# Hybrid mLSTM and state-space layer step with gated convolutional feed-forward

A Trainium2 kernel in Tile, and a series of changes to it. Each change is traced through the code, then its result is given.

`Stream` loads raw weight tiles by DMA and splits each piece into `hi` and `lo` parts, and `run_groups` forms every output tile in a PSUM bank from three matmuls per k slice: high by high, high by low and low by high. The opening transposes `x_prompt` and `x_sample` on TensorE into `XH` and `XL`, which hold 16 feature blocks of 320 token columns, 256 prompt and 64 sample. Generator tasks carry the recurrent states, norms and convolutions between groups; named flags decide where their code is emitted, and tile dependencies order the engines. Tags such as `act`, `bk`, `rx`, `c` and `rows` have a fixed number of slots, taken in first-write order. The feed-forward runs in three column ranges, and a tail after `tasks.drain()` applies the second layer norm and stores `y_prompt` and `y_sample`.

## The inputs

The reference program's inputs, by name, type and shape:

~~~text
x_prompt: float32 [1, 256, 2048]
x_sample: float32 [8, 8, 2048]
state_mlstm_C: float32 [1, 8, 4, 256, 256]
state_mlstm_n: float32 [1, 8, 4, 256]
state_mlstm_m: float32 [1, 8, 4]
state_ssm: float32 [1, 8, 16, 64, 128]
state_ssm_conv: float32 [1, 8, 3, 1536]
state_ffn_conv: float32 [1, 8, 2, 11008]
w_in: float32 [1, 2048, 6680]
mlstm_b_i: float32 [1, 4]
mlstm_b_f: float32 [1, 4]
mlstm_norm_w: float32 [1, 1024]
ssm_conv_w: float32 [1, 4, 1536]
ssm_conv_b: float32 [1, 1536]
ssm_dt_bias: float32 [1, 16]
ssm_A_log: float32 [1, 16]
ssm_D: float32 [1, 16]
ssm_norm_w: float32 [1, 1024]
w_out: float32 [1, 2048, 2048]
ln1_g: float32 [1, 2048]
ln1_b: float32 [1, 2048]
ffn_w_up: float32 [1, 2048, 11008]
ffn_conv_w: float32 [1, 3, 11008]
ffn_conv_b: float32 [1, 11008]
ffn_w_down: float32 [1, 5504, 2048]
ln2_g: float32 [1, 2048]
ln2_b: float32 [1, 2048]
~~~

## The kernel

This version passes the check below. Parts that the changes do not touch are left out, as marked.

~~~python
from contextlib import ExitStack
import concourse.bass as bass
import concourse.tile as tile
from concourse import mybir
F32 = mybir.dt.float32
F32R = mybir.dt.float32r
I32 = mybir.dt.int32
AF = mybir.ActivationFunctionType
ALU = mybir.AluOpType
AX = mybir.AxisListType
NT = 320
D = 2048
ALPHA = 2.0 ** 0.25
LN_EPS = 1e-5
GN_EPS = 1e-6
BIG = 1e30
class Stream:
    RB, HB = 4, 5
    def __init__(self, nc, pool):
        self.nc, self.pool = nc, pool
        self.raws, self.qs = [], []
        self.rt, self.left, self.got = {}, {}, {}
        self.live = self.nr = self.nq = 0
        self.foreign = set()
    def add(self, src):
        self.raws.append(src)
        self.left[len(self.raws) - 1] = 0
        return len(self.raws) - 1
# ... lines 29 to 32 left out
    def load(self, upto=None, own=()):
        own = list(own)
        while self.nr < len(self.raws) and (own or self.live < self.RB):
            if upto is not None and self.nr >= upto:
                return
            src = self.raws[self.nr]
            if own:
                t = own.pop(0)
                self.foreign.add(self.nr)
            else:
                t = self.pool.tile([128, 1024], F32, name=f"raw{self.nr}", tag="raw", bufs=self.RB)
                self.live += 1
            t = t[:, 0:src.shape[1] * src.shape[2]].rearrange("p (k m) -> p k m", m=src.shape[2])
            m = src.shape[2]
            step = m if self.nr else 128
            for c in range(0, m, step):
                self.nc.sync.dma_start(t[:, :, c:c + step], src[:, :, c:c + step])
            self.rt[self.nr] = t
            self.nr += 1
    def split_to(self, q):
        nc = self.nc
        while self.nq <= min(q, len(self.qs) - 1):
            self.load()
            r, k0, nk, c0 = self.qs[self.nq]
            hi = self.pool.tile([128, 4, 128], F32R, name=f"hi{self.nq}", tag="hi", bufs=self.HB)
            lo = self.pool.tile([128, 4, 128], F32R, name=f"lo{self.nq}", tag="lo", bufs=self.HB)
            h, l = hi[:, 0:nk, :], lo[:, 0:nk, :]
            src = self.rt[r][:, k0:k0 + nk, c0:c0 + 128]
            nc.scalar.activation(h, src, AF.Copy)
            nc.vector.tensor_tensor(l, src, h.bitcast(F32), ALU.subtract)
            self.got[self.nq] = (hi, lo)
            self.nq += 1
            self.left[r] -= 1
            if self.left[r] == 0:
                del self.rt[r]
                if r not in self.foreign:
                    self.live -= 1
        self.load()
    def get(self, q):
        self.split_to(q + self.HB - 1 if q else 0)
        return self.got.pop(q)
class Unit:
    def __init__(self, key, nk):
        self.key, self.nk = key, nk
        self.q = []
def plan(st, groups, weights, nk=16):
    res = []
    for grp in groups:
# ... lines 81 to 93 left out
    def __init__(self):
        self.run = []
        self.clk = 0.0
    def add(self, g, front=False):
        self.run.insert(0 if front else len(self.run), [self.clk, g])
    def start(self, g):
        r = next(g)
        self.run.insert(0, [self.clk + {None: 2500, "w": 0}.get(r, r), g])
# ... lines 102 to 123 left out
    def drain(self):
        while self.run:
            if not self.step():
                later = [e[0] for e in self.run if e[0] > self.clk]
                if not later:
                    raise RuntimeError("a background task waits for ever")
                self.clk = min(later)
def hybrid_step(tc, I, O):
    with ExitStack() as ctx, tc.manual_schedule():
        _hybrid_step(ctx, tc, I, O)
def _hybrid_step(ctx, tc, I, O):
    nc = tc.nc
    V, A, G = nc.vector, nc.scalar, nc.gpsimd
    dma, gdma = nc.sync.dma_start, nc.gpsimd.dma_start
    PSUM = bass.MemoryType.PSUM
    uid = [0]
    flags = set()
    def nm(s):
        uid[0] += 1
        return f"{s}_{uid[0]}"
    def f32(ap):
        return ap.bitcast(F32)
    def blk(ap, start, stride, n):
        return ap[:, start:start + stride * n].rearrange("p (b c) -> p b c", c=stride)
    def by(ap, c):
        return ap.rearrange("p (b c) -> p b c", c=c)
    def pcopy(out, in_):
        G.tensor_scalar(out, in_, 1.0, 0.0, ALU.mult, ALU.add)
    def bcl(ap, n):
        return ap.unsqueeze(len(ap.shape)).broadcast_to(list(ap.shape) + [n])
    cp = ctx.enter_context(tc.tile_pool(name="cp", bufs=1))
    wp = ctx.enter_context(tc.tile_pool(name="wp", bufs=1))
    actp = ctx.enter_context(tc.tile_pool(name="actp", bufs=1))
    pp = ctx.enter_context(tc.tile_pool(name="pp", bufs=1, space=PSUM))
    dp = ctx.enter_context(tc.tile_pool(name="dp", bufs=1, space=bass.MemoryType.DRAM))
    def bank():
        return pp.tile([128, 512], F32, name=nm("bk"), tag="bk", bufs=8)
    class Halves:
        def __init__(self, name, w=NT, pool=actp, tag="act", bufs=4):
            self.make = lambda h: pool.tile([128, 8 * w], F32R, name=nm(name), tag=tag, bufs=bufs).rearrange(
# ... lines 164 to 174 left out
    def mm(out, lhsT, rhs, start, stop):
        n = 1
        for x in rhs.shape[1:]:
            n *= x
        tasks.clk += max(0.424 * n, 92) if rhs.dtype == F32R else max(1.69 * n, 200)
        nc.tensor.matmul(out, lhsT=lhsT, rhs=rhs, start=start, stop=stop)
    def transpose(out, in_):
        p = in_.shape[0]
        b = in_.base_partition()
        tasks.clk += 108
        nc.tensor.transpose(out, in_, ident[b:b + p, b:b + p])
    def ensure(name):
        while name not in flags:
            if not tasks.step():
                tasks.clk += 500
    def wait(*names):
        while not all(n in flags for n in names):
            yield "w"
    TS = (slice(0, 128), slice(128, 256), slice(192, NT))
    ident = cp.tile([128, 128], F32, name="ident")
    ones = cp.tile([128, 128], F32, name="ones")
    cols = cp.tile([128, 108], F32, name="cols")
    C_G1, C_B1, C_NM, C_NS, C_CW, C_CB = 0, 16, 32, 40, 48, 96
    def col(i):
        return cols[:, i:i + 1]
    def run_groups(groups, mvh, mvl, kmap, done, budget, before=None, n=NT, mark=None, each=None):
        for us in groups:
            for o in us:
                o.ps = bank()
            for s in range(4):
                for o in us:
                    q, k0, nk = o.q[s]
                    if before is not None:
                        before(us.index(o), s)
                    hi, lo = st.get(q)
                    for kk in range(nk):
                        k = k0 + kk
                        if each is not None:
                            each(us.index(o), s, kk)
                        xh, xl = mvh(kmap(k))[:, 0:n], mvl(kmap(k))[:, 0:n]
                        ps = o.ps[:, 0:n]
                        mm(ps, hi[:, kk, :], xh, k == 0, False)
                        mm(ps, hi[:, kk, :], xl, False, False)
                        mm(ps, lo[:, kk, :], xh, False, k == o.nk - 1)
                    if s == 3:
                        done(o.key, o.ps)
                    if mark and o is groups[-1][-1]:
                        flags.add((mark, s))
                    tasks.pump(budget)
            before = each = None
    def ktiles(w, k, n, c, m):
        return w[128 * k:128 * (k + n), c:c + m].rearrange("(k p) m -> p k m", p=128)
    def rsqrt(pool, x, eps, shape, step=0):
        i = pool.tile(shape, I32, name=nm("rsi"))
        y = pool.tile(shape, F32, name=nm("rsy"))
        u = pool.tile(shape, F32, name=nm("rsu"))
        V.tensor_scalar(x, x, eps, None, ALU.add)
        V.tensor_scalar(i, x.bitcast(I32), 1, None, ALU.logical_shift_right)
        V.tensor_scalar(y.bitcast(I32), i, -1, 0x5F3759DF, ALU.mult, ALU.add)
        for _ in range(3):
            V.tensor_tensor(u, y, y, ALU.mult)
            V.scalar_tensor_tensor(u, u, -0.5, x, ALU.mult, ALU.mult)
            V.scalar_tensor_tensor(y, u, 1.5, y, ALU.add, ALU.mult)
            yield step
        return y
# ... lines 240 to 255 left out
    def tile_of(pool, sizes):
        def make(tag, shape, dt=F32):
# ... lines 258 to 262 left out
            t = pool.tile([128, size], dt, name=nm(tag), tag=tag, bufs=n)
# ... lines 264 to 273 left out
    def in_weights(u, k, n, m):
        base = {"q": 0, "k": 1024, "v": 2048, "o": 3072, "z": 4104, "x": 5128}[u[0]]
        return ktiles(w_in, k, n, base + 128 * u[1], m)
    def out_k(k):
        return (k + 8) % 16
    def pairs(us):
        return [us[i:i + 2] for i in range(0, len(us), 2)]
    in_units = [("x", i) for i in (8, 9, 10, 11, 0, 1, 2, 3, 4, 5, 6, 7)]
    in_units += [(n, i) for n in "qkvzo" for i in range(8)]
    in_groups = plan(st, [in_units[0:4]] + pairs(in_units[4:]), in_weights)
    ms = list(range(16))
    first4 = [ms[0:4]] + pairs(ms[4:])
    out_groups = plan(st, first4, lambda u, k, n, m: ktiles(I["w_out"][0], out_k(k), n, 128 * u, m))
    cuts = [0, 14, 28, 43]
    ffn_groups = []
    for j in range(3):
        k0, k1 = cuts[j], cuts[j + 1]
        ups = [[i + 43 * s for i in p] for p in pairs(list(range(k0, k1))) for s in (0, 1)]
        if j == 0:
            ups[0:2] = [ups[0] + ups[1]]
        ug = plan(st, ups, lambda u, k, n, m: ktiles(I["ffn_w_up"][0], k, n, 128 * u, m))
        dg = plan(st, first4 if j < 2 else first4[:-1] + [[14], [15]],
                  lambda u, k, n, m: ktiles(I["ffn_w_down"][0], k0 + k, n, 128 * u, m), k1 - k0)
        ffn_groups.append((ug, dg))
    mctx = ctx.enter_context(ExitStack())
    mp = mctx.enter_context(tc.tile_pool(name="mp", bufs=1))
    mt = tile_of(mp, {"T12": (1, 3096), "T10": (3, 2560), "T4": (12, 1032), "T2": (12, 516), "T1": (6, 128)})
    def sm(shape, dt=F32, name="sm"):
        return mp.tile(shape, dt, name=nm(name))
    XH, XL = Halves("XH"), Halves("XL")
    xT = dp.tile([128, 16, NT], F32, name="xT")
    box = {}
    G.memset(ones, 1.0)
    warm = bank()
    for _ in range(13):
        mm(warm[:, 0:128], ones, ones, True, True)
    def x_load(c):
        t = mt("T4", [128, 2, 512])
        src = I["x_prompt"][0, :, 512 * c:512 * c + 512].rearrange("(i p) f -> p i f", p=128)
        if c:
            dma(t, src)
        else:
            dma(t[:, :, 0:256], src[:, :, 0:256])
            nc.scalar.dma_start(ident, I["c_ident"])
        box["x", c] = t
    def x_transpose(c, kks=range(4)):
        t = box["x", c]
        if kks[-1] == 3:
            flags.add(("xt", c))
            del box["x", c]
        for kk in kks:
            k = 4 * c + kk
            ps = bank()
            for i in range(2):
                transpose(ps[:, 128 * i:128 * i + 128], t[:, i, 128 * kk:128 * kk + 128])
            if k % 2 == 0:
                transpose(ps[:, 256:384], xs_in[:, 64 * k:64 * k + 128])
                parts = [(slice(0, NT), ps[:, 0:NT])]
                box["xs"] = ps
            else:
                parts = [(slice(0, 256), ps[:, 0:256]), (slice(256, NT), box.pop("xs")[:, NT:384])]
            for o, src in parts:
                A.activation(XH(k)[:, o], src, AF.Copy)
            for o, src in parts:
                V.tensor_tensor(XL(k)[:, o], src, f32(XH(k))[:, o], ALU.subtract)
    def keep_x():
        pg = bank()
        for c in range(4):
            yield from wait(("xt", c))
            yield 1000 if c else 11500
            ts = []
            for k in (4 * c, 4 * c + 2):
                t = mt("T4", [128, 2, NT])
                G.tensor_tensor(t, f32(XH(k, 2)), f32(XL(k, 2)), ALU.add)
                ts.append(t)
            yield 4000
            for kk in range(4):
                mm(pg[32 * kk:32 * kk + 32, 0:NT], gw[:, 4 * c + kk, :], ts[kk // 2][:, kk % 2, :], c == 0, c == 3)
            tasks.clk -= 3 * 541
            for k, t in zip((4 * c, 4 * c + 2), ts):
                dma(xT[:, k:k + 2, :], t)
        yield from gate_task(pg)
    xs_in = mt("T10", [128, 1024])
    xs_src = I["x_sample"].rearrange("b t (j e f) -> e (b t) j f", e=2, f=128)
    def xs_load(eng, a, b):
        for e in range(2):
            eng.dma_start(xs_in[64 * e:64 * e + 64, 128 * a:128 * b].rearrange("p (j f) -> p j f", f=128), xs_src[e][:, a:b, :])
    x_load(0)
    xs_load(nc.scalar, 0, 2)
    own = [mt("T4", [128, 1024]) for _ in range(4)]
    st.load(1, own[0:1])
    dma(box["x", 0][:, :, 256:512], I["x_prompt"][0, :, 256:512].rearrange("(i p) f -> p i f", p=128))
    st.load(2, own[1:2])
    xs_load(nc.sync, 2, 4)
    x_load(1)
    st.load(3, own[2:3])
    xs_load(nc.sync, 4, 8)
    st.load(4, own[3:4])
    x_load(2)
    st.load(6)
    x_load(3)
    st.load(8)
    gw = mt("T2", [128, 16, 32])
    G.memset(gw[:, :, 24:32], 0.0)
    w = w_in.rearrange("(k p) m -> p k m", p=128)
    dma(gw[:, :, 0:8], w[:, :, 4096:4104])
    dma(gw[:, :, 8:24], w[:, :, 6664:6680])
    gbias = sm([128, 24], name="gbias")
    alog = sm([128, 16], name="alog")
# ... lines 383 to 390 left out
    def swapped(out, in_):
        for e in range(2):
            gdma(out[64 * e:64 * e + 64], in_[64 - 64 * e:128 - 64 * e])
# ... lines 394 to 436 left out
    d_m = dp.tile([4, NT], F32, name="d_m")
    d_w = dp.tile([4, 72], F32, name="d_w")
    d_b = dp.tile([16, NT], F32, name="d_b")
    d_s = dp.tile([16, 72], F32, name="d_s")
# ... lines 441 to 556 left out
    XS = mt("T10", [128, 8, NT])
# ... lines 558 to 599 left out
    def ssd_cb():
        yield from wait("gates", *[("x", i) for i in range(8, 12)])
        yield
        B, C = box["B"], box["C"]
# ... lines 604 to 625 left out
    def ssd_bc():
        yield from wait("gates", *[("x", i) for i in range(8, 12)])
        B, C = box["B"], box["C"]
# ... lines 629 to 700 left out
    def gather(out, y):
        for c in range(4):
            gdma(out[8 * c:8 * c + 8], y[32 * c:32 * c + 8])
# ... lines 704 to 707 left out
        def load(b):
            t = mt("T4", [128, 8, 128])
            dma(t, s_src[b].rearrange("(j q) n -> q j n", q=128))
            tiles[b] = t
# ... lines 712 to 768 left out
        def load(j):
            t = mt("T4", [128, 2, NT])
            dma(t, d_b[2 * j:2 * j + 2].unsqueeze(0).broadcast_to([128, 2, NT]))
            bcr[j] = t
# ... lines 773 to 788 left out
        def make2(j):
            for w in made[j][0]:
                V.tensor_tensor(w, w, cbm[j // 4], ALU.mult)
# ... lines 792 to 885 left out
    def v_task(i, ps):
# ... lines 887 to 889 left out
        if i == 0:
            yield from wait("ssd")
            VT = mt("T12", [128, 3, 4, 258])
# ... lines 893 to 896 left out
            flags.add("VT")
        yield from wait("VT")
        VT = box["VT"]
        pt = bank()
# ... lines 901 to 908 left out
    def ml_setup():
# ... lines 910 to 919 left out
        wb = sm([128, 4, 72], name="wb")
        dma(wb, d_w.unsqueeze(0).broadcast_to([128, 4, 72]))
        box["mbig"], box["wb"] = mbig, wb
        box["qz"] = [mt("T2", [128, 2, 8, 32]) for _ in range(2)]
# ... lines 924 to 927 left out
    def ml_scores():
        yield from wait("setup")
        for h in range(4):
            yield from wait(("q", 2 * h + 1), ("k", 2 * h + 1))
            Q, K = box["Q"], box["K"]
            if h > 1:
                yield from wait(("pv", h - 2))
            Mb = mt("T2", [128, NT])
            dma(Mb, d_m[h:h + 1].broadcast_to([128, NT]))
            yield 4000
            w = mt("T2", [128, 512])
            G.memset(w[:, 384:448], BIG)
            for (o0, o1, c0, i) in ((0, 256, 0, 0), (256, 384, 128, 1), (448, 512, 256, 2)):
                b0 = min(o0, 384)
                V.scalar_tensor_tensor(w[:, o0:o1], Mb[:, c0:c0 + o1 - o0], TT1[:, i, h:h + 1],
                                       box["mbig"][:, b0:b0 + o1 - o0], ALU.subtract, ALU.max)
            A.activation(w, w, AF.Exp, scale=-1.0)
            ps = bank()
# ... lines 946 to 949 left out
            V.tensor_tensor(w[64:128, 448:512], ps[64:128, 448:512], w[64:128, 448:512], ALU.mult)
            pcopy(w[0:64, 448:512], ident[0:64, 0:64])
            box["P", h] = w
            flags.add(("P", h))
            yield
    def ml_prompt_state():
        yield from wait("setup")
        pn = sm([128, 8])
        for h in range(4):
            yield from wait(("k", 2 * h + 1))
            K = box["K"]
            ps = bank()
            for i in range(2):
                for e in range(2):
                    c = 256 * i + 128 * e
                    transpose(ps[:, c:c + 128], K[:, 2 * h + e, 128 * i:128 * i + 128])
            kt = mt("T2", [128, 2, 256])
            for i in range(2):
                A.activation(kt[:, i, :], ps[:, 256 * i:256 * i + 256], AF.Copy, scale=TT2[:, i, h:h + 1])
            yield
            yield from wait(("v", 2 * h + 1))
            yield
            cn = mt("T2", [128, 2, 256])
            for e in range(2):
                ps = bank()
                for i in range(2):
                    mm(ps[:, 0:258], kt[:, i, 128 * e:128 * e + 128], box["VT"][:, i, h, :], i == 0, i == 1)
                A.activation(cn[:, e, :], ps[:, 0:256], AF.Copy)
                V.tensor_copy(pn[:, 2 * h + e:2 * h + e + 1], ps[:, 256:257])
                yield
            dma(O["p_C"][0, 0, h].rearrange("(e p) f -> p e f", p=128), cn)
        ps = bank()
        transpose(ps[0:8, 0:128], pn)
        po = sm([8, 128])
        V.tensor_copy(po, ps[0:8, 0:128])
        yield
        gdma(O["p_n"][0, 0].rearrange("h (e p) -> (h e) p", p=128), po)
    def ml_ops():
        yield from wait("setup")
        nn = sm([128, 8, 4, 2])
        wb = box["wb"]
        V.tensor_tensor(nn, n0f.rearrange("p (b h e) -> p b h e", h=4, e=2),
                        bcl(wb[:, :, 64:72].rearrange("p h b -> p b h"), 2), ALU.mult)
        for h in range(4):
            yield from wait(("k", 2 * h + 1), ("v", 2 * h + 1))
            if h > 1:
                yield from wait(("acc", h - 2))
            hs = slice(2 * h, 2 * h + 2)
            ks, vs = box["K"][:, hs, 256:NT], box["vs"][:, hs, :]
            kw, kh, kl, vh, vl = (mt("T1", [128, 2, 64], F32R if n else F32) for n in range(5))
            V.tensor_tensor(kw, ks, wb[:, h, 0:64].unsqueeze(1).broadcast_to([128, 2, 64]), ALU.mult)
            V.tensor_copy(kh, kw)
            V.tensor_tensor(kl, kw, f32(kh), ALU.subtract)
            V.tensor_copy(vh, vs)
            V.tensor_tensor(vl, vs, f32(vh), ALU.subtract)
            kn = sm([128, 2, 8])
            V.tensor_reduce(kn, kw.rearrange("p a (b t) -> p a b t", t=8), AX.X, ALU.add)
            V.tensor_tensor(nn[:, :, h, :], nn[:, :, h, :], kn.rearrange("p e b -> p b e"), ALU.add)
            k4 = mt("T4", [128, 2, 16, 4, 8])
            yield 1500
            for n in range(4):
                pcopy(k4[:, 0, :, n, :], f32(kl if n % 2 else kh).rearrange("p e (b t) -> p (e b) t", t=8))
                pcopy(k4[:, 1, :, n, :], f32(vl if n > 1 else vh).rearrange("p e (b t) -> p (e b) t", t=8))
            yield 9000
            kv = mt("T4", [128, 2, 2, 256], F32R)
            for c in range(2):
                ps = bank()
                for x in range(2):
                    for e in range(2):
                        o = 256 * x + 128 * e
                        r = 8 * e + 4 * x
                        transpose(ps[:, o:o + 128], k4[:, c, r:r + 4, :, :].rearrange("p b k t -> p (b k t)"))
                A.activation(kv[:, c, :, :], ps.rearrange("p (a b) -> p a b", a=2), AF.Copy)
                yield 0
            box["kv", h] = kv
            flags.add(("kv", h))
        ps = bank()
        transpose(ps[0:64, 0:128], nn.rearrange("p b h e -> p (b h e)"))
        no = mt("T1", [64, 128])
        V.tensor_copy(no, ps[0:64, 0:128])
        yield
        gdma(O["s_n"][0].rearrange("b h (e p) -> (b h e) p", p=128), no)
    def ml_chunks():
# ... lines 1033 to 1040 left out
        def load(n):
            h, x = divmod(n, 4)
            t = mt("T4", [128, 2, 2, 258])
            for b, d in enumerate(dram(c_src, n)):
                dma(t[:, b, :, 0:256], d)
            pcopy(t[:, :, :, 256:257], n0v[:, 2 * x:2 * x + 2, h, :].unsqueeze(3))
            cts[n] = t
        def store(n):
            t = cts.pop(n)
            for b, d in enumerate(dram(c_dst, n)):
                dma(d, t[:, b, :, 0:256])
        for n in range(4):
            load(n)
        yield 2000
        for h in range(4):
            yield from wait(("q", 2 * h + 1))
            qz = box["qz"][h % 2]
            pcopy(qz[:, :, :, 0:8], box["Q"][:, 2 * h:2 * h + 2, 256:NT].rearrange("p e (b t) -> p e b t", t=8))
            flags.add(("qz", h))
            yield from wait(("kv", h))
            kv = box.pop(("kv", h))
            yield 5000
            for x in range(2):
                n0 = 4 * h + 2 * x
                ps = bank()
                for e in range(2):
                    for b in range(4):
                        mm(ps[32 * b:32 * b + 32, 0:257], qz[:, e, 4 * x + b, :], cts[n0 + b // 2][:, b % 2, e, 0:257],
                           e == 0, e == 1)
                yi = mt("T2", [128, 258])
                A.activation(yi[:, 0:257], ps[:, 0:257], AF.Copy, scale=TT3[:, x, 96 + h:97 + h])
                gather(box["VT"][32 * x:32 * x + 32, 2, h, 0:257], yi[:, 0:257])
                yield 500
                pss = [bank() for _ in range(4)]
                for e in range(2):
                    for b in range(4):
                        r = slice(32 * b, 32 * b + 32)
                        mm(pss[b][:, 256 * e:256 * e + 256], kv[r, 0, x, 128 * e:128 * e + 128], kv[r, 1, x, :], True, True)
                tasks.clk -= 6 * 108
                for b in range(4):
                    bb = 4 * x + b
                    cb = cts[n0 + b // 2][:, b % 2, :, 0:256]
                    V.scalar_tensor_tensor(cb, cb, wb[:, h, 64 + bb:65 + bb], pss[b].rearrange("p (e f) -> p e f", e=2),
                                           ALU.mult, ALU.add)
                yield 1500
                for n in (n0, n0 + 1):
                    store(n)
                for n in (n0 + 4, n0 + 5):
                    if n < 16:
                        load(n)
                yield 5000
            flags.add(("acc", h))
    def ml_out(h):
        if h:
            yield from wait(("pv", h - 1))
        yield from wait(("P", h), *[("v", 2 * h + e) for e in range(2)])
        yield 3000
        VT, P, Q = box["VT"], box.pop(("P", h)), box["Q"]
        num = mt("T4", [128, 3, 258])
        ps = bank()
        mm(ps[:, 0:258], P[:, 0:128], VT[:, 0, h, :], True, True)
        A.activation(num[:, 0, :], ps[:, 0:258], AF.Copy)
        yield 0
        ps = bank()
        mm(ps[:, 0:258], P[:, 128:256], VT[:, 0, h, :], True, False)
        mm(ps[:, 0:258], P[:, 256:384], VT[:, 1, h, :], False, True)
        A.activation(num[:, 1, :], ps[:, 0:258], AF.Copy)
        yield 0
        yield from wait(("acc", h))
        yield
        ps = bank()
        mm(ps[:, 0:258], P[:, 384:512], VT[:, 2, h, :], True, True)
        A.activation(num[:, 2, :], ps[:, 0:258], AF.Copy)
        flags.add(("pv", h))
        yield
        st6, mv = sm([128, 3, 6]), sm([128, 3, 2])
        for i in range(3):
            V.bn_stats(st6[:, i, :], num[:, i, 0:256])
            V.bn_aggr(mv[:, i, :], st6[:, i, :])
        den, sc, nbias, var = (sm([128, 3]) for _ in range(4))
        V.scalar_tensor_tensor(den, num[:, :, 256], -1.0, num[:, :, 256], ALU.mult, ALU.max)
        V.tensor_tensor(den, den, TT1[:, :, 64 + h], ALU.max)
        V.reciprocal(den, den)
        V.tensor_tensor(var, den, den, ALU.mult)
        V.tensor_tensor(var, var, mv[:, :, 1], ALU.mult)
        rs = yield from rsqrt(mp, var, GN_EPS, [128, 3], 1500)
        V.tensor_tensor(sc, den, rs, ALU.mult)
        V.scalar_tensor_tensor(nbias, mv[:, :, 0], -1.0, sc, ALU.mult, ALU.mult)
        yield
        for i in range(3):
            A.activation(num[:, i, 0:256], num[:, i, 0:256], AF.Identity, scale=sc[:, i:i + 1],
                         bias=nbias[:, i:i + 1])
        yield from wait(("qz", h))
        yield 8000
        for e in range(2):
            ps = bank()
            for i in (2, 0, 1):
                transpose(ps[:, TS[i]], num[:, i, 128 * e:128 * e + 128])
            A.activation(Q[:, 2 * h + e, :], ps[:, 0:NT], AF.Copy, scale=col(C_NM + 2 * h + e))
            yield 0
        flags.add(("hn", h))
    def o_task(i, ps):
# ... lines 1143 to 1146 left out
        if i % 2:
            ts = [box.pop(("o", i - 1)), box.pop(("o", i))]
            for t in ts:
                A.activation(t, t, AF.Sigmoid)
# ... lines 1151 to 1155 left out
    def in_done(u, ps):
# ... lines 1157 to 1159 left out
            k_unit(u[1], ps)
        else:
            tasks.start({"x": conv_task, "v": v_task, "z": z_task, "o": o_task}[u[0]](u[1], ps))
    def start_x(u, s):
        if u == s == 0:
            x_transpose(0, [0])
            st.split_to(0)
            x_transpose(0, [1])
            for _ in range(4):
                mm(warm[:, 0:128], ones, ones, True, True)
        if u == 3 and s < 3:
            x_transpose(s + 1)
    def each_x(u, s, kk):
        if u == s == 0 and kk == 1:
            x_transpose(0, [2, 3])
    MH, ML = Halves("MH"), Halves("ML")
    def split_mix(h, src, k, e):
        A.activation(MH(8 * h + k, 2), src[:, k:k + 2, :], AF.Copy)
        e.tensor_tensor(ML(8 * h + k, 2), src[:, k:k + 2, :], f32(MH(8 * h + k, 2)), ALU.subtract)
    def mix_parts():
        yield from wait("mixs", ("in", 1))
# ... lines 1181 to 1185 left out
        for i in range(4):
# ... lines 1187 to 1190 left out
            yield 0
    tasks.start(load_small())
    tasks.add(keep_x())
    for t in (ssd_cb(), ssd_bc(), ssd_x4(), ssd_xdt(), ssd_sample(), ssd_heads(), conv_state(), ssd_norm(),
              mix_parts(), ml_setup(), ml_scores(), ml_ops(), ml_chunks(), *(ml_out(h) for h in range(4)), ml_prompt_state()):
        tasks.add(t)
    run_groups(in_groups, XH, XL, lambda k: k, in_done, 1300, before=start_x, mark="in", each=each_x)
    first = []
    run_groups(out_groups[0:1], MH, ML, out_k, lambda m, ps: first.append((m, ps)), 1300,
               before=lambda u, s: ensure(("mix", s)))
    tasks.drain()
    mctx.close()
    fp = ctx.enter_context(tc.tile_pool(name="fp", bufs=1))
    NX = NT + 2
    fr = tile_of(fp, {"big": (3, 16 * NX), "c": (12, 346), "rx": (2, 4 * NT), "rows": (2, 2304), "dg": (2, 384)})
    def fsm(shape, dt=F32):
        return fp.tile(shape, dt, name=nm("fsm"))
    hist = fp.tile([128, 16, 86], F32, name="hist")
    fst = fp.tile([128, 18, 86], F32, name="fst")
    fcol = fp.tile([128, 4, 86], F32, name="fcol")
    def ffn_consts():
        hr = fr("rows", [86, 16, 128])
        for b in range(8):
            dma(hr[:, 2 * b:2 * b + 2, :], I["state_ffn_conv"][0, b].rearrange("r (i p) -> i r p", p=128))
            yield 5000
        wr = fr("rows", [86, 4, 128])
        dma(wr[:, 0:3, :], I["ffn_conv_w"][0].rearrange("j (i p) -> i j p", p=128))
        yield 5000
        dma(wr[:, 3, :], I["ffn_conv_b"][0].rearrange("(i p) -> i p", p=128))
        yield 20000
        ps = bank()
# ... lines 1222 to 1239 left out
    DH, DL = fr("big", [128, 16, NX], F32R), fr("big", [128, 16, NX], F32R)
# ... lines 1241 to 1278 left out
    def out_done(m, ps):
        tasks.start(out_task(m, ps))
# ... lines 1281 to 1285 left out
    def ln1():
        yield from wait(("d", 15))
        yield 2000
        ps = bank()
        sst = fsm([128, 3, 2])
        for i in range(3):
            for a, s in enumerate((s1, s2)):
                mm(ps[:, 4 * i + 2 * a:4 * i + 2 * a + 2], s[:, TS[i]], ones[:, 0:2], True, True)
        V.tensor_scalar(sst, ps[:, 0:12].rearrange("p (i a b) -> p i a b", i=3, b=2)[:, :, :, 0], 1.0 / D, None, ALU.mult)
        var = fsm([128, 3])
        dm = diag3(fr("dg", [128, 3, 128]), lambda i: sst[:, i, 0:1])
        V.tensor_tensor(var, sst[:, :, 0], sst[:, :, 0], ALU.mult)
        V.tensor_tensor(var, sst[:, :, 1], var, ALU.subtract)
        V.tensor_scalar(var, var, 0.0, None, ALU.max)
        rs = at_once(rsqrt(fp, var, LN_EPS, [128, 3]))
        yield 2500
        dg = diag3(fr("dg", [128, 3, 128]), lambda i: rs[:, i:i + 1])
        ps = colbc(dm)
        A.activation(delta, ps[:, 0:NT], AF.Copy)
        yield 1000
        ps = colbc(dg)
        A.activation(rsb, ps[:, 0:NT], AF.Copy)
        flags.add("ln1")
        yield 1000
        for m in range(16):
            t = dd[:, m, 0:NT]
            G.tensor_tensor(t, t, delta, ALU.subtract)
            yield 3000
            V.scalar_tensor_tensor(t, t, col(C_G1 + m), rsb, ALU.mult, ALU.mult)
            yield 3000
            A.activation(t, t, AF.Identity, bias=col(C_B1 + m))
            yield 3500
        yield from wait("up0")
        for m in range(16):
            t = dd[:, m, 0:NT]
            A.activation(DH[:, m, 0:NT], t, AF.Copy)
            V.tensor_tensor(DL[:, m, 0:NT], t, f32(DH[:, m, 0:NT]), ALU.subtract)
            flags.add(("x1", m))
            yield 1500
    cg = {}
    def up_task(i, ps, first, HH, HL, slot):
        xp = fr("c", [128, 346])
        xs = blk(xp, 258, 10, 8)
        G.memset(xp[:, 0:2], 0.0)
        if first:
            yield from wait("ln1", "ffn_consts")
            pg = fsm([128, 2])
            V.tensor_scalar(pg[:, 0:1], ps[:, NT:NT + 1], -1.0, None, ALU.mult)
            V.tensor_copy(pg[:, 1:2], ps[:, NT + 1:NX])
            t = fr("c", [128, NT])
            V.scalar_tensor_tensor(t, delta, pg[:, 0:1], ps[:, 0:NT], ALU.mult, ALU.add)
            G.tensor_tensor(t, t, rsb, ALU.mult)
            yield 2500
            src, kw = t, dict(bias=pg[:, 1:2])
        else:
            src, kw = ps, {}
        f = AF.Identity if first else AF.Copy
        A.activation(xp[:, 2:258], src[:, 0:256], f, **kw)
        A.activation(xs[:, :, 2:10], by(src[:, 256:NT], 8), f, **kw)
        pcopy(xs[:, :, 0:2], by(hist[:, :, i], 2))
        yield 2500 if first else 0
        pcopy(by(fst[:, :, i], 2), blk(xp, 256, 10, 9)[:, :, 0:2])
        c = fr("c", [128, 346])
        A.activation(c[:, 0:336], xp[:, 0:336], AF.Identity, scale=fcol[:, 0, i:i + 1], bias=fcol[:, 3, i:i + 1])
        for j in (1, 2):
            V.scalar_tensor_tensor(c[:, 0:336], xp[:, j:j + 336], fcol[:, j, i:i + 1], c[:, 0:336], ALU.mult, ALU.add)
# ... lines 1352 to 1357 left out
        yield from wait(("g", i - 43))
        g = cg.pop(i - 43)
        V.tensor_tensor(g[:, 0:336], g[:, 0:336], c[:, 0:336], ALU.mult)
        yield 1000
        for o, s in ((slice(0, 256), g[:, 0:256]), (slice(256, NT), blk(g, 258, 10, 8)[:, :, 0:8])):
            h, l = HH(slot)[:, o], HL(slot)[:, o]
            if o.start:
                h, l = by(h, 8), by(l, 8)
            A.activation(h, s, AF.Copy)
            V.tensor_tensor(l, s, f32(h), ALU.subtract)
        flags.add(("h", i - 43))
        yield 0
    fin = {}
    lnst, agg, amv = fsm([128, 3, 15, 6]), fsm([128, 3, 9]), fsm([128, 3, 2])
    def fstate():
        yield from wait("up2")
        yield 5000
        r = fr("rows", [86, 18, 128])
        for a in range(5):
            ps = bank()
            n = min(4, 18 - 4 * a)
            for j in range(n):
                transpose(ps[0:86, 128 * j:128 * j + 128], fst[:, 4 * a + j, :])
            A.activation(r[:, 4 * a:4 * a + n, :], ps[0:86, 0:128 * n].rearrange("p (a b) -> p a b", b=128), AF.Copy)
            yield 3000
        gdma(O["p_fconv"][0, 0].rearrange("r (i p) -> i r p", p=128), r[:, 0:2, :])
        for b in range(8):
            gdma(O["s_fconv"][0, b].rearrange("r (i p) -> i r p", p=128), r[:, 2 * b + 2:2 * b + 4, :])
    def down_task(j, m, ps):
        a = dd[:, m, 0:NT]
        if j == 2 and m == 15:
            for t in (slice(0, 128), slice(128, NT)):
                V.tensor_tensor(a[:, t], a[:, t], ps[:, t], ALU.add)
        elif j:
# ... lines 1392 to 1397 left out
            return
        yield 2500 if m < 15 else 0
        pt = bank()
        for i in range(3):
            transpose(pt[:, 128 * i:128 * i + 128], a[:, TS[i]])
        for i in range(3):
            V.bn_stats(lnst[:, i, m, :] if m < 15 else agg[:, i, 3:9], pt[:, 128 * i:128 * i + 128])
        if m == 14:
            for i in range(3):
                V.bn_aggr(amv[:, i, :], lnst[:, i, :, :])
            V.tensor_copy(agg[:, :, 1], amv[:, :, 0])
            V.tensor_scalar(agg[:, :, 2], amv[:, :, 1], 1920.0, 2048.0 * LN_EPS, ALU.mult, ALU.add)
        if m == 15:
            fin["pt"] = pt
        else:
            times_g(m, pt)
        yield 0
    def times_g(m, pt):
        c = slice(128 * m, 128 * m + 128)
        r01, r2, gbc = fin["r01"], fin["r2"], fin["g"]
        V.tensor_tensor(r01[:, :, c], pt[:, 0:256].rearrange("p (i f) -> p i f", i=2),
                        gbc[:, c].unsqueeze(1).broadcast_to([128, 2, 128]), ALU.mult)
        V.tensor_tensor(r2[:, c], pt[64:128, 256:384], gbc[64:128, c], ALU.mult)
    def gb_rows():
        m, n = fsm([5, 1]), fsm([5, 1])
        V.tensor_reduce(m, ident[0:5, 0:4].rearrange("p (a b) -> p a b", a=1)[:, :, 0::2], AX.X, ALU.add)
        V.tensor_tensor(m, m, ident[0:5, 3:4], ALU.add)
        V.tensor_scalar(n, m, -1.0, 1.0, ALU.mult, ALU.add)
        rows = fr("rows", [5, D], F32R)
        for h in range(2):
            s = slice(1024 * h, 1024 * h + 1024)
            t = fr("rx", [5, 1024])
            gdma(t[0:3], I["ln2_g"][:, s].broadcast_to([3, 1024]))
            gdma(t[3:5], I["ln2_b"][:, s].broadcast_to([2, 1024]))
            yield 6000
            A.activation(rows[:, s], t, AF.Copy)
            V.tensor_tensor(t, t, f32(rows[:, s]), ALU.subtract)
            yield
            V.tensor_scalar(t, t, n, None, ALU.mult)
            V.scalar_tensor_tensor(rows[:, s], f32(rows[:, s]), m, t, ALU.mult, ALU.add)
            yield
        fin["rows"] = rows
    tasks.add(ln1(), front=True)
    tasks.add(fstate())
    for j in range(3):
        ug, dg = ffn_groups[j]
        H = {}
        def up_done(i, ps):
            if not H:
                H["h"], H["l"] = Halves("HH"), Halves("HL")
            tasks.start(up_task(i, ps, j == 0, H["h"], H["l"], i % 43 - cuts[j]))
        def down_done(m, ps):
            tasks.start(down_task(j, m, ps))
        run_groups(ug, lambda k: DH[:, k, :], lambda k: DL[:, k, :], lambda k: k, up_done, 1300, n=NT if j else NX)
        flags.add(f"up{j}")
        if j == 2:
            fin["r01"], r2g = fr("big", [128, 2, D]), fr("big", [128, 2, D])
            fin["r2"], fin["g"] = r2g[64:128, 0, :], r2g[:, 1, :]
            gdma(fin["g"], I["ln2_g"].broadcast_to([128, D]))
            G.memset(agg[:, :, 0], 1920.0)
            tasks.add(gb_rows())
        def need_h(u, s):
            ensure(("h", min(cuts[j] + 4 * s + 3, cuts[j + 1] - 1)))
        run_groups(dg, H["h"], H["l"], lambda k: k, down_done, 1300, before=need_h)
    tasks.drain()
    mv, nb2, rs, nhalf = fsm([128, 3, 2]), fsm([128, 3]), fsm([128, 3]), fsm([128, 3])
    nbc, nbr = fsm([128, 3, 5], F32R), fr("dg", [5, 384], F32R)
    G.memset(nhalf, -0.5)
    G.memset(f32(nbc), 1.0)
    for i in range(3):
        V.bn_aggr(mv[:, i, :], agg[:, i, :])
    G.tensor_tensor(rs, mv[:, :, 1], nhalf, ALU.pow)
    V.scalar_tensor_tensor(nb2, mv[:, :, 0], -1.0, rs, ALU.mult, ALU.mult)
    V.tensor_copy(nbc[:, :, 0:2], bcl(nb2, 2))
    V.tensor_tensor(nbc[:, :, 2], nb2, f32(nbc[:, :, 0]), ALU.subtract)
    warm = bank()
    for _ in range(6):
        mm(warm[:, 0:256], ones, fin["g"][:, 0:256], True, True)
    ps = bank()
    for i in range(3):
        transpose(ps[0:5, 128 * i:128 * i + 128], f32(nbc[:, i, :]))
    times_g(15, fin["pt"])
    V.tensor_copy(nbr, ps[0:5, 0:384])
    ys = O["y_sample"].rearrange("b t f -> (b t) f")
    for c in range(4):
        s = slice(512 * c, 512 * c + 512)
        for i in (2, 0, 1):
            t = fin["r2"][:, s] if i == 2 else fin["r01"][:, i, s]
            w = bank()
            mm(w, nbr[:, 128 * i:128 * i + 128], fin["rows"][:, s], True, True)
            if i == 2:
                A.activation(t, t, AF.Copy, scale=rs[64:128, i:i + 1])
                w2 = fr("rx", [128, 512])[64:128]
                A.activation(w2, w[64:128, :], AF.Copy)
                G.tensor_tensor(t, t, w2, ALU.add)
                if c:
                    nc.scalar.dma_start(*late)
                late = ys[:, s], t
            else:
                V.scalar_tensor_tensor(t, t, rs[:, i:i + 1], w, ALU.mult, ALU.add)
                dma(O["y_prompt"][0, 128 * i:128 * i + 128, s], t)
    nc.scalar.dma_start(*late)
_INS = ["x_prompt", "x_sample", "state_mlstm_C", "state_mlstm_n", "state_mlstm_m", "state_ssm", "state_ssm_conv",
        "state_ffn_conv", "w_in", "mlstm_b_i", "mlstm_b_f", "mlstm_norm_w", "ssm_conv_w", "ssm_conv_b",
        "ssm_dt_bias", "ssm_A_log", "ssm_D", "ssm_norm_w", "w_out", "ln1_g", "ln1_b", "ffn_w_up", "ffn_conv_w",
        "ffn_conv_b", "ffn_w_down", "ln2_g", "ln2_b"]
_OUTS = {"y_prompt": (1, 256, 2048), "y_sample": (8, 8, 2048), "p_C": (1, 1, 4, 256, 256), "p_n": (1, 1, 4, 256),
         "p_m": (1, 1, 4), "p_ssm": (1, 1, 16, 64, 128), "p_sconv": (1, 1, 3, 1536), "p_fconv": (1, 1, 2, 11008),
         "s_C": (1, 8, 4, 256, 256), "s_n": (1, 8, 4, 256), "s_m": (1, 8, 4), "s_ssm": (1, 8, 16, 64, 128),
         "s_sconv": (1, 8, 3, 1536), "s_fconv": (1, 8, 2, 11008)}
def _constants():
# ... lines 1509 to 1519 left out
    ok = np.zeros((128, 448), bool)
    s = np.arange(128)[:, None]
    ok[:, 0:256] = np.arange(256)[None] >= s
    ok[:, 256:384] = np.arange(128)[None] >= s
    s, t = np.arange(64)[:, None], np.arange(64)[None]
    ok[0:64, 384:448] = (t // 8 == s // 8) & (t >= s)
    sel = np.zeros((4, 32, 2, 2, 4, 8), np.float32)
# ... lines 1527 to 1537 left out
def kernel(**inputs):
    import numpy as _np
    import concourse.bacc as _bacc
    import concourse.tile as _tile
    from concourse import mybir as _mybir
    from concourse.bass_utils import run_bass_kernel_spmd as _run
# ... lines 1544 to 1546 left out
    aps_in = {n: nc.dram_tensor(n, a.shape, _mybir.dt.from_np(a.dtype), kind="ExternalInput").ap()
              for n, a in arrays.items()}
    aps_out = {n: nc.dram_tensor(n, s, _mybir.dt.float32, kind="ExternalOutput").ap() for n, s in _OUTS.items()}
# ... lines 1550 to 1554 left out
~~~

## The check

Each version is built for the chip and then run in the instruction-level simulator with its race detector on. The run must end, and the outputs must be finite and agree with the reference within bounds. A version can fail by a data race (a PSUM bank conflict among them), a semaphore race, a deadlock, NaN or inf, wrong values, a read of memory that it has not written, or a refusal by the build. The simulator fills memory that was never written with NaN and refuses most reads of bytes that still belong to an earlier tile. Tile gives a tile its slot at its first write; tiles of one tag take their slots in the order in which the code first writes them, while other ready work may be reordered; a deadlock over slots is found when the kernel is built.

## Change 1, to the kernel above

~~~diff
--- before.py
+++ after.py
@@ -302,6 +302,7 @@
         return mp.tile(shape, dt, name=nm(name))
     XH, XL = Halves("XH"), Halves("XL")
     xT = dp.tile([128, 16, NT], F32, name="xT")
+    d_kt, d_vt = dp.tile([128, 2, 4, 256], F32, name="d_kt"), dp.tile([128, 2, 4, 258], F32, name="d_vt")
     box = {}
     G.memset(ones, 1.0)
     warm = bank()
@@ -954,7 +955,6 @@
             yield
     def ml_prompt_state():
         yield from wait("setup")
-        pn = sm([128, 8])
         for h in range(4):
             yield from wait(("k", 2 * h + 1))
             K = box["K"]
@@ -967,23 +967,11 @@
             for i in range(2):
                 A.activation(kt[:, i, :], ps[:, 256 * i:256 * i + 256], AF.Copy, scale=TT2[:, i, h:h + 1])
             yield
-            yield from wait(("v", 2 * h + 1))
+            dma(d_kt[:, :, h, :], kt)
+            yield from wait(("v", 2 * h), ("v", 2 * h + 1))
             yield
-            cn = mt("T2", [128, 2, 256])
-            for e in range(2):
-                ps = bank()
-                for i in range(2):
-                    mm(ps[:, 0:258], kt[:, i, 128 * e:128 * e + 128], box["VT"][:, i, h, :], i == 0, i == 1)
-                A.activation(cn[:, e, :], ps[:, 0:256], AF.Copy)
-                V.tensor_copy(pn[:, 2 * h + e:2 * h + e + 1], ps[:, 256:257])
-                yield
-            dma(O["p_C"][0, 0, h].rearrange("(e p) f -> p e f", p=128), cn)
-        ps = bank()
-        transpose(ps[0:8, 0:128], pn)
-        po = sm([8, 128])
-        V.tensor_copy(po, ps[0:8, 0:128])
-        yield
-        gdma(O["p_n"][0, 0].rearrange("h (e p) -> (h e) p", p=128), po)
+            dma(d_vt[:, :, h, :], box["VT"][:, 0:2, h, :])
+            yield
     def ml_ops():
         yield from wait("setup")
         nn = sm([128, 8, 4, 2])
@@ -1088,7 +1076,7 @@
                 for n in (n0 + 4, n0 + 5):
                     if n < 16:
                         load(n)
-                yield 5000
+                yield 5000 if n0 < 14 else 0
             flags.add(("acc", h))
     def ml_out(h):
         if h:
@@ -1123,7 +1111,7 @@
         V.reciprocal(den, den)
         V.tensor_tensor(var, den, den, ALU.mult)
         V.tensor_tensor(var, var, mv[:, :, 1], ALU.mult)
-        rs = yield from rsqrt(mp, var, GN_EPS, [128, 3], 1500)
+        rs = yield from rsqrt(mp, var, GN_EPS, [128, 3], 1500 if h < 3 else 0)
         V.tensor_tensor(sc, den, rs, ALU.mult)
         V.scalar_tensor_tensor(nbias, mv[:, :, 0], -1.0, sc, ALU.mult, ALU.mult)
         yield
@@ -1131,7 +1119,7 @@
             A.activation(num[:, i, 0:256], num[:, i, 0:256], AF.Identity, scale=sc[:, i:i + 1],
                          bias=nbias[:, i:i + 1])
         yield from wait(("qz", h))
-        yield 8000
+        yield 8000 if h < 3 else 3000
         for e in range(2):
             ps = bank()
             for i in (2, 0, 1):
@@ -1418,6 +1406,29 @@
         V.tensor_tensor(r01[:, :, c], pt[:, 0:256].rearrange("p (i f) -> p i f", i=2),
                         gbc[:, c].unsqueeze(1).broadcast_to([128, 2, 128]), ALU.mult)
         V.tensor_tensor(r2[:, c], pt[64:128, 256:384], gbc[64:128, c], ALU.mult)
+    def p_operands():
+        yield from wait(("h", 42), "gb")
+        yield 10000
+        fin["k"], fin["v"] = [], {}
+        for i in range(2):
+            t = fr("rx", [128, 4, 256])
+            dma(t, d_kt[:, i, :, :])
+            fin["k"].append(t)
+            yield 5000
+        for h in range(4):
+            for i in range(2):
+                fin["v"][i, h] = fr("c", [128, 258])
+                dma(fin["v"][i, h], d_vt[:, i, h, :])
+            yield 5000
+    def p_state(h):
+        for e in range(2):
+            ps = bank()
+            for i in range(2):
+                mm(ps[:, 0:258], fin["k"][i][:, h, 128 * e:128 * e + 128], fin["v"][i, h], i == 0, i == 1)
+            t = fr("c", [128, 258])
+            A.activation(t, ps[:, 0:258], AF.Copy)
+            dma(O["p_C"][0, 0, h, 128 * e:128 * e + 128, :], t[:, 0:256])
+            pcopy(pn[:, 2 * h + e:2 * h + e + 1], t[:, 256:257])
     def gb_rows():
         m, n = fsm([5, 1]), fsm([5, 1])
         V.tensor_reduce(m, ident[0:5, 0:4].rearrange("p (a b) -> p a b", a=1)[:, :, 0::2], AX.X, ALU.add)
@@ -1437,6 +1448,7 @@
             V.scalar_tensor_tensor(rows[:, s], f32(rows[:, s]), m, t, ALU.mult, ALU.add)
             yield
         fin["rows"] = rows
+        flags.add("gb")
     tasks.add(ln1(), front=True)
     tasks.add(fstate())
     for j in range(3):
@@ -1456,12 +1468,14 @@
             gdma(fin["g"], I["ln2_g"].broadcast_to([128, D]))
             G.memset(agg[:, :, 0], 1920.0)
             tasks.add(gb_rows())
+            tasks.add(p_operands())
         def need_h(u, s):
             ensure(("h", min(cuts[j] + 4 * s + 3, cuts[j + 1] - 1)))
         run_groups(dg, H["h"], H["l"], lambda k: k, down_done, 1300, before=need_h)
     tasks.drain()
     mv, nb2, rs, nhalf = fsm([128, 3, 2]), fsm([128, 3]), fsm([128, 3]), fsm([128, 3])
     nbc, nbr = fsm([128, 3, 5], F32R), fr("dg", [5, 384], F32R)
+    pn, w2s = fsm([128, 8]), fr("rows", [128, 2048])
     G.memset(nhalf, -0.5)
     G.memset(f32(nbc), 1.0)
     for i in range(3):
@@ -1470,9 +1484,8 @@
     V.scalar_tensor_tensor(nb2, mv[:, :, 0], -1.0, rs, ALU.mult, ALU.mult)
     V.tensor_copy(nbc[:, :, 0:2], bcl(nb2, 2))
     V.tensor_tensor(nbc[:, :, 2], nb2, f32(nbc[:, :, 0]), ALU.subtract)
-    warm = bank()
-    for _ in range(6):
-        mm(warm[:, 0:256], ones, fin["g"][:, 0:256], True, True)
+    for h in range(3):
+        p_state(h)
     ps = bank()
     for i in range(3):
         transpose(ps[0:5, 128 * i:128 * i + 128], f32(nbc[:, i, :]))
@@ -1481,7 +1494,7 @@
     ys = O["y_sample"].rearrange("b t f -> (b t) f")
     for c in range(4):
         s = slice(512 * c, 512 * c + 512)
-        for i in (2, 0, 1):
+        for i in range(3):
             t = fin["r2"][:, s] if i == 2 else fin["r01"][:, i, s]
             w = bank()
             mm(w, nbr[:, 128 * i:128 * i + 128], fin["rows"][:, s], True, True)
@@ -1490,13 +1503,13 @@
                 w2 = fr("rx", [128, 512])[64:128]
                 A.activation(w2, w[64:128, :], AF.Copy)
                 G.tensor_tensor(t, t, w2, ALU.add)
-                if c:
-                    nc.scalar.dma_start(*late)
-                late = ys[:, s], t
             else:
                 V.scalar_tensor_tensor(t, t, rs[:, i:i + 1], w, ALU.mult, ALU.add)
                 dma(O["y_prompt"][0, 128 * i:128 * i + 128, s], t)
-    nc.scalar.dma_start(*late)
+        if c:
+            dma(*late)
+        late = ys[:, s], fin["r2"][:, s]
+    dma(*late)
 _INS = ["x_prompt", "x_sample", "state_mlstm_C", "state_mlstm_n", "state_mlstm_m", "state_ssm", "state_ssm_conv",
         "state_ffn_conv", "w_in", "mlstm_b_i", "mlstm_b_f", "mlstm_norm_w", "ssm_conv_w", "ssm_conv_b",
         "ssm_dt_bias", "ssm_A_log", "ssm_D", "ssm_norm_w", "w_out", "ln1_g", "ln1_b", "ffn_w_up", "ffn_conv_w",
~~~

The change stages the operands of `p_C` and `p_n` in `d_kt` and `d_vt`, moves their matmuls into `p_state` at the kernel's end, and reorders the final stores. Two things are to be checked: whether every head of `O["p_C"]` and all of `O["p_n"]` are still written, and whether the `rx` slots of `fin["k"]` are free when the final loop's `w2` needs one.

`p_state(h)` stores `O["p_C"][0, 0, h, 128 * e:128 * e + 128, :]` for e = 0 and 1, and the diff calls it under `for h in range(3):`. That gives 6 blocks of 128 rows, for heads 0, 1 and 2, where four heads need 8. The diff also deletes the store of `cn` that wrote each head in `ml_prompt_state`, so the 256 rows of head 3 get no data.

For `O["p_n"]` the diff deletes the `transpose` of `pn`, the copy into `po` and the `gdma`, and adds none of them back. The new `pn` receives columns 0 to 5 through `pcopy` and goes nowhere. The operands of head 3 are loaded into `fin["v"]` and go unused.

Tag `rx` has 2 slots, and `fin["k"]` fills both after `gb_rows` has finished with them. Their last readers are the matmuls of `p_state(2)`, issued ahead of the final loop, so each `w2` finds a slot. The slots hold; head 3 of `p_C` and all of `p_n` stay unwritten, which the simulator shows as NaN.

Verdict: it produces NaN or inf.

Result: the version produced NaN or inf.

~~~text
output 0 (1, 256, 2048): relative error 2.542e-06 (under 2e-2 is asked for); farthest at (0, 248, 138): 1.296741008758545 for 1.2967791557312012
output 1 (8, 8, 2048): relative error 2.364e-06 (under 2e-2 is asked for); farthest at (6, 5, 486): -2.748004913330078 for -2.747972011566162
output 2 (1, 1, 4, 256, 256): relative error nan (under 2e-2 is asked for); farthest at (0, 0, 3, 0, 0): nan for 0.015303228981792927; 65536 of 262144 elements are not finite
output 3 (1, 1, 4, 256): relative error nan (under 2e-2 is asked for); farthest at (0, 0, 0, 0): nan for 0.06865045428276062; 1024 of 1024 elements are not finite
output 4 (1, 1, 4): relative error 4.433e-07 (under 2e-2 is asked for); farthest at (0, 0, 2): 1.9356516599655151 for 1.9356507062911987
[cut]
~~~

## Change 2, to the kernel above

~~~diff
--- before.py
+++ after.py
@@ -354,20 +354,20 @@
                 dma(xT[:, k:k + 2, :], t)
         yield from gate_task(pg)
     xs_in = mt("T10", [128, 1024])
-    xs_src = I["x_sample"].rearrange("b t (j e f) -> e (b t) j f", e=2, f=128)
+    xs_src = I["x_sample"].rearrange("b t f -> (b t) f")
     def xs_load(eng, a, b):
         for e in range(2):
-            eng.dma_start(xs_in[64 * e:64 * e + 64, 128 * a:128 * b].rearrange("p (j f) -> p j f", f=128), xs_src[e][:, a:b, :])
+            eng.dma_start(xs_in[64 * e:64 * e + 64, a:b], xs_src[:, 1024 * e + a:1024 * e + b])
     x_load(0)
-    xs_load(nc.scalar, 0, 2)
+    xs_load(nc.scalar, 0, 256)
     own = [mt("T4", [128, 1024]) for _ in range(4)]
     st.load(1, own[0:1])
     dma(box["x", 0][:, :, 256:512], I["x_prompt"][0, :, 256:512].rearrange("(i p) f -> p i f", p=128))
+    xs_load(nc.sync, 256, 512)
     st.load(2, own[1:2])
-    xs_load(nc.sync, 2, 4)
     x_load(1)
     st.load(3, own[2:3])
-    xs_load(nc.sync, 4, 8)
+    xs_load(nc.sync, 512, 1024)
     st.load(4, own[3:4])
     x_load(2)
     st.load(6)
~~~

The change loads `x_sample` into `xs_in` as two contiguous feature halves, one per 64 partitions, and moves one of the loads earlier. Two things are to be checked: whether `xs_in[:, 64 * k:64 * k + 128]` in `x_transpose` yields the features that `XH(k)` and `XH(k + 1)` must hold, and whether the `xs_load` calls together write every column of `xs_in` that is transposed.

`xs_load` now writes `xs_src[:, 1024 * e + a:1024 * e + b]` to partitions `64 * e` to `64 * e + 63`, so column c of half e is feature 1024e + c. `x_transpose` is unchanged: at even k it transposes `xs_in[:, 64 * k:64 * k + 128]`, which is columns 128j to 128j + 127 with j = k / 2. Bank columns 256–319 therefore carry block j, and 320–383 carry block 8 + j.

The consumers expect blocks k and k + 1. `ps[:, 0:NT]` goes to `XH(k)`, and `box.pop("xs")[:, NT:384]` goes to token columns 256–319 of `XH(k + 1)`. At k = 2 the tile `XH(2)` gets block 1 and `XH(3)` gets block 9. Only block 0 at k = 0 and block 15 at k = 14 land where they belong; 14 of 16 are misplaced, and `XL` repeats the error.

The ranges 0–256, 256–512 and 512–1024 do cover all 1024 columns, and all precede the transposes, so nothing unwritten is read. Every product with `w_in`, and the copy of x in `xT`, uses permuted sample features; the 256 prompt columns are untouched.

Verdict: it gives wrong values.

Result: the version gave wrong values.

~~~text
output 0 (1, 256, 2048): relative error 2.542e-06 (under 2e-2 is asked for); farthest at (0, 248, 138): 1.296741008758545 for 1.2967791557312012
output 1 (8, 8, 2048): relative error 1.365e+00 (under 2e-2 is asked for); farthest at (5, 0, 1622): 13.964667320251465 for -3.745290994644165
output 2 (1, 1, 4, 256, 256): relative error 2.844e-06 (under 2e-2 is asked for); farthest at (0, 0, 3, 212, 107): -0.0950014516711235 for -0.09499695152044296
output 3 (1, 1, 4, 256): relative error 2.549e-06 (under 2e-2 is asked for); farthest at (0, 0, 3, 5): 0.20383206009864807 for 0.20382991433143616
output 4 (1, 1, 4): relative error 4.433e-07 (under 2e-2 is asked for); farthest at (0, 0, 2): 1.9356516599655151 for 1.9356507062911987
[cut]
~~~

## Change 3, to the kernel above

~~~diff
--- before.py
+++ after.py
@@ -1163,15 +1163,11 @@
     def start_x(u, s):
         if u == s == 0:
             x_transpose(0, [0])
-            st.split_to(0)
-            x_transpose(0, [1])
-            for _ in range(4):
-                mm(warm[:, 0:128], ones, ones, True, True)
         if u == 3 and s < 3:
             x_transpose(s + 1)
     def each_x(u, s, kk):
-        if u == s == 0 and kk == 1:
-            x_transpose(0, [2, 3])
+        if u == s == 0 and kk < 3:
+            x_transpose(0, [kk + 1])
     MH, ML = Halves("MH"), Halves("ML")
     def split_mix(h, src, k, e):
         A.activation(MH(8 * h + k, 2), src[:, k:k + 2, :], AF.Copy)
~~~

The change removes the early `st.split_to(0)` and four `warm` matmuls from `start_x`, and has `each_x` transpose one further block of chunk 0 before each of the first three k steps. Two things are to be checked: whether `XH(k)` and `XL(k)` are written before the `mm` calls that read them, and whether the bank in `box["xs"]` stays live from each even `k` to its odd successor.

`x_transpose(0, [0])` in `start_x` writes `XH(0)` and `XL(0)` before the first piece. `run_groups` calls `each` ahead of the three `mm` of each `kk`, so `each_x` writes block 1 at kk = 0, block 2 at kk = 1 and block 3 at kk = 2, each one step before its reader. Units 1 to 3 come later and find all four. The weights do not rest on the removed call: `st.get(q)` runs `split_to` through at least q before `got.pop(q)`. Nothing reads `warm`, so its four matmuls carry no data.

At k = 0 `box["xs"]` is set in `start_x` and popped at kk = 0 for k = 1; at k = 2 it is set at kk = 1 and popped at kk = 2. The `mm` calls of kk = 1 fall between, but they write the unit's own bank. Up to k = 3 the first writers in the printed lines are `warm`, the banks of k = 0 and 1, one `o.ps`, and the banks of k = 2 and 3: 6 tiles for 8 slots. The even bank's tile is held until the odd step's `V.tensor_tensor` has read it.

Verdict: it passes the check.

Result: the version passed the check.

## Change 4, to the kernel above

~~~diff
--- before.py
+++ after.py
@@ -302,6 +302,7 @@
         return mp.tile(shape, dt, name=nm(name))
     XH, XL = Halves("XH"), Halves("XL")
     xT = dp.tile([128, 16, NT], F32, name="xT")
+    d_kt, d_vt = dp.tile([128, 2, 4, 256], F32, name="d_kt"), dp.tile([128, 2, 4, 258], F32, name="d_vt")
     box = {}
     G.memset(ones, 1.0)
     warm = bank()
@@ -954,7 +955,6 @@
             yield
     def ml_prompt_state():
         yield from wait("setup")
-        pn = sm([128, 8])
         for h in range(4):
             yield from wait(("k", 2 * h + 1))
             K = box["K"]
@@ -967,23 +967,11 @@
             for i in range(2):
                 A.activation(kt[:, i, :], ps[:, 256 * i:256 * i + 256], AF.Copy, scale=TT2[:, i, h:h + 1])
             yield
-            yield from wait(("v", 2 * h + 1))
+            dma(d_kt[:, :, h, :], kt)
+            yield from wait(("v", 2 * h), ("v", 2 * h + 1))
             yield
-            cn = mt("T2", [128, 2, 256])
-            for e in range(2):
-                ps = bank()
-                for i in range(2):
-                    mm(ps[:, 0:258], kt[:, i, 128 * e:128 * e + 128], box["VT"][:, i, h, :], i == 0, i == 1)
-                A.activation(cn[:, e, :], ps[:, 0:256], AF.Copy)
-                V.tensor_copy(pn[:, 2 * h + e:2 * h + e + 1], ps[:, 256:257])
-                yield
-            dma(O["p_C"][0, 0, h].rearrange("(e p) f -> p e f", p=128), cn)
-        ps = bank()
-        transpose(ps[0:8, 0:128], pn)
-        po = sm([8, 128])
-        V.tensor_copy(po, ps[0:8, 0:128])
-        yield
-        gdma(O["p_n"][0, 0].rearrange("h (e p) -> (h e) p", p=128), po)
+            dma(d_vt[:, :, h, :], box["VT"][:, 0:2, h, :])
+            yield
     def ml_ops():
         yield from wait("setup")
         nn = sm([128, 8, 4, 2])
@@ -1088,7 +1076,7 @@
                 for n in (n0 + 4, n0 + 5):
                     if n < 16:
                         load(n)
-                yield 5000
+                yield 5000 if n0 < 14 else 0
             flags.add(("acc", h))
     def ml_out(h):
         if h:
@@ -1123,7 +1111,7 @@
         V.reciprocal(den, den)
         V.tensor_tensor(var, den, den, ALU.mult)
         V.tensor_tensor(var, var, mv[:, :, 1], ALU.mult)
-        rs = yield from rsqrt(mp, var, GN_EPS, [128, 3], 1500)
+        rs = yield from rsqrt(mp, var, GN_EPS, [128, 3], 1500 if h < 3 else 0)
         V.tensor_tensor(sc, den, rs, ALU.mult)
         V.scalar_tensor_tensor(nbias, mv[:, :, 0], -1.0, sc, ALU.mult, ALU.mult)
         yield
@@ -1131,7 +1119,7 @@
             A.activation(num[:, i, 0:256], num[:, i, 0:256], AF.Identity, scale=sc[:, i:i + 1],
                          bias=nbias[:, i:i + 1])
         yield from wait(("qz", h))
-        yield 8000
+        yield 8000 if h < 3 else 3000
         for e in range(2):
             ps = bank()
             for i in (2, 0, 1):
@@ -1418,6 +1406,29 @@
         V.tensor_tensor(r01[:, :, c], pt[:, 0:256].rearrange("p (i f) -> p i f", i=2),
                         gbc[:, c].unsqueeze(1).broadcast_to([128, 2, 128]), ALU.mult)
         V.tensor_tensor(r2[:, c], pt[64:128, 256:384], gbc[64:128, c], ALU.mult)
+    def p_operands():
+        yield from wait(("h", 42), "gb")
+        yield 10000
+        fin["k"], fin["v"] = [], {}
+        for i in range(2):
+            t = fr("rx", [128, 4, 256])
+            dma(t, d_kt[:, i, :, :])
+            fin["k"].append(t)
+            yield 5000
+        for h in range(4):
+            for i in range(2):
+                fin["v"][i, h] = fr("c", [128, 258])
+                dma(fin["v"][i, h], d_vt[:, i, h, :])
+            yield 5000
+    def p_state(h):
+        for e in range(2):
+            ps = bank()
+            for i in range(2):
+                mm(ps[:, 0:258], fin["k"][i][:, h, 128 * e:128 * e + 128], fin["v"][i, h], i == 0, i == 1)
+            t = fr("c", [128, 258])
+            A.activation(t, ps[:, 0:258], AF.Copy)
+            dma(O["p_C"][0, 0, h, 128 * e:128 * e + 128, :], t[:, 0:256])
+            pcopy(pn[:, 2 * h + e:2 * h + e + 1], t[:, 256:257])
     def gb_rows():
         m, n = fsm([5, 1]), fsm([5, 1])
         V.tensor_reduce(m, ident[0:5, 0:4].rearrange("p (a b) -> p a b", a=1)[:, :, 0::2], AX.X, ALU.add)
@@ -1437,6 +1448,7 @@
             V.scalar_tensor_tensor(rows[:, s], f32(rows[:, s]), m, t, ALU.mult, ALU.add)
             yield
         fin["rows"] = rows
+        flags.add("gb")
     tasks.add(ln1(), front=True)
     tasks.add(fstate())
     for j in range(3):
@@ -1456,12 +1468,14 @@
             gdma(fin["g"], I["ln2_g"].broadcast_to([128, D]))
             G.memset(agg[:, :, 0], 1920.0)
             tasks.add(gb_rows())
+            tasks.add(p_operands())
         def need_h(u, s):
             ensure(("h", min(cuts[j] + 4 * s + 3, cuts[j + 1] - 1)))
         run_groups(dg, H["h"], H["l"], lambda k: k, down_done, 1300, before=need_h)
     tasks.drain()
     mv, nb2, rs, nhalf = fsm([128, 3, 2]), fsm([128, 3]), fsm([128, 3]), fsm([128, 3])
     nbc, nbr = fsm([128, 3, 5], F32R), fr("dg", [5, 384], F32R)
+    pn, w2s = fsm([128, 8]), fr("rows", [128, 2048])
     G.memset(nhalf, -0.5)
     G.memset(f32(nbc), 1.0)
     for i in range(3):
@@ -1470,9 +1484,8 @@
     V.scalar_tensor_tensor(nb2, mv[:, :, 0], -1.0, rs, ALU.mult, ALU.mult)
     V.tensor_copy(nbc[:, :, 0:2], bcl(nb2, 2))
     V.tensor_tensor(nbc[:, :, 2], nb2, f32(nbc[:, :, 0]), ALU.subtract)
-    warm = bank()
-    for _ in range(6):
-        mm(warm[:, 0:256], ones, fin["g"][:, 0:256], True, True)
+    for h in range(3):
+        p_state(h)
     ps = bank()
     for i in range(3):
         transpose(ps[0:5, 128 * i:128 * i + 128], f32(nbc[:, i, :]))
@@ -1481,13 +1494,21 @@
     ys = O["y_sample"].rearrange("b t f -> (b t) f")
     for c in range(4):
         s = slice(512 * c, 512 * c + 512)
+        if c == 1:
+            p_state(3)
+        if c == 2:
+            pt = bank()
+            transpose(pt[0:8, 0:128], pn)
+            po = fsm([8, 128])
+            A.activation(po, pt[0:8, 0:128], AF.Copy)
+            gdma(O["p_n"][0, 0].rearrange("h (e p) -> (h e) p", p=128), po)
         for i in (2, 0, 1):
             t = fin["r2"][:, s] if i == 2 else fin["r01"][:, i, s]
             w = bank()
             mm(w, nbr[:, 128 * i:128 * i + 128], fin["rows"][:, s], True, True)
             if i == 2:
                 A.activation(t, t, AF.Copy, scale=rs[64:128, i:i + 1])
-                w2 = fr("rx", [128, 512])[64:128]
+                w2 = w2s[64:128, s]
                 A.activation(w2, w[64:128, :], AF.Copy)
                 G.tensor_tensor(t, t, w2, ALU.add)
                 if c:
~~~

The change stages the operands of `p_C` and `p_n` in `d_kt` and `d_vt`, computes both outputs in the kernel's tail through `p_state`, and moves `w2` into `w2s`. Two things are to be checked: whether the slots of tags `rx`, `c` and `rows` come free in first-write order for `fin["k"]`, `fin["v"]`, `t` and `w2s`, and whether `pn` holds all four heads before its transpose.

Tag `rx` has 2 slots. `p_operands` waits for `"gb"`, added after the last use of both `gb_rows` tiles, and then `fin["k"]` takes the two; `w2` asks for none. Tag `c` has 12: after `("h", 42)`, the flag of the last up unit, `fin["v"]` takes 8, and each `t` of `p_state` is freed by its own store and `pcopy`, neither of which needs another `c` slot. Tag `rows` has 2: `fin["rows"]` keeps one, and the tile `r` of `fstate` gives up the other after its stores, all issued before `tasks.drain()` returns. `w2s` is first written in the loop, and each c writes its own `w2s[64:128, s]` before `G.tensor_tensor` reads it.

`p_state` fills `pn` columns 2h and 2h + 1: columns 0–5 before the loop, 6 and 7 at c == 1. The transpose stands at c == 2, after all 8. `pcopy` reads `t` in SBUF, as it must: the Trainium skill's page "PSUM — Partial Sum Buffer" gives GpSimd no PSUM access. The store order `(h e) p` matches column 2h + e, so both outputs are complete.

Verdict: it passes the check.

Result: the version passed the check.
